# A change to a kernel

A Trainium2 kernel in raw Bass. Each change is traced through the code before it is run; then its result is given, and at the end why.

## The inputs

From the reference program:

~~~python
D_MODEL = 1024
BATCH = 1
SEQ = 512
DEPTH = 1
CONV_WIDTH = 512
CONV_KERNEL = 31
N_HEADS = 8
HEAD_K = 64
HEAD_V = 64
KEY_DIM = N_HEADS * HEAD_K
VAL_DIM = N_HEADS * HEAD_V
SHORT_CONV = 4
CHUNK = 64
N_GROUPS = 4
EXPERTS_PER_GROUP = 8
N_EXPERTS = N_GROUPS * EXPERTS_PER_GROUP
TOP_K = 2
D_EXPERT = 256
EPS = 1e-6
IN_SPLITS = (2 * CONV_WIDTH, KEY_DIM, KEY_DIM, VAL_DIM, VAL_DIM, N_HEADS, N_HEADS, D_MODEL, D_MODEL)
D_IN = 2 * CONV_WIDTH + 2 * KEY_DIM + 2 * VAL_DIM + 2 * N_HEADS + 2 * D_MODEL
kernel_name = 'hybrid_conformer_gdn_hiermoe'
_drawn_inputs = setup_inputs
def setup_inputs(seed: int = 0) -> dict:
    key = jax.random.key(seed)
    ks = jax.random.split(key, 24)
    L = DEPTH
    def nrm(k, shape, scale):
        return jax.random.normal(k, shape, dtype=jnp.float32) * scale
    def gain(k, shape):
        return 1.0 + 0.01 * jax.random.normal(k, shape, dtype=jnp.float32)
    dt = jnp.exp(jax.random.uniform(ks[12], (L, N_HEADS), minval=np.log(1e-3), maxval=np.log(1e-1)))
    return {
        'x': nrm(ks[0], (BATCH, SEQ, D_MODEL), 1.0),
        'norm_mix_gain': gain(ks[1], (L, D_MODEL)),
        'w_in': nrm(ks[2], (L, D_MODEL, D_IN), D_MODEL ** -0.5),
        'conv_dw_w': nrm(ks[3], (L, CONV_KERNEL, CONV_WIDTH), CONV_KERNEL ** -0.5),
        'conv_dw_b': nrm(ks[4], (L, CONV_WIDTH), 0.01),
        'conv_ln_gain': gain(ks[5], (L, CONV_WIDTH)),
        'conv_ln_bias': nrm(ks[6], (L, CONV_WIDTH), 0.01),
        'w_conv_out': nrm(ks[7], (L, CONV_WIDTH, D_MODEL), CONV_WIDTH ** -0.5),
        'gdn_conv_w': nrm(ks[8], (L, SHORT_CONV, 2 * KEY_DIM + VAL_DIM), SHORT_CONV ** -0.5),
        'gdn_a_log': jnp.log(jax.random.uniform(ks[9], (L, N_HEADS), minval=1.0, maxval=16.0)),
        'gdn_dt_bias': jnp.log(jnp.expm1(dt)),
        'gdn_norm_gain': gain(ks[10], (L, HEAD_V)),
        'w_gdn_out': nrm(ks[11], (L, VAL_DIM, D_MODEL), VAL_DIM ** -0.5),
        'w_out': nrm(ks[13], (L, D_MODEL, D_MODEL), D_MODEL ** -0.5),
        'norm_ffn_gain': gain(ks[14], (L, D_MODEL)),
        'w_router_group': nrm(ks[15], (L, D_MODEL, N_GROUPS), D_MODEL ** -0.5),
        'b_router_group': nrm(ks[16], (L, N_GROUPS), 0.01),
        'w_router_expert': nrm(ks[17], (L, D_MODEL, N_EXPERTS), D_MODEL ** -0.5),
        'b_router_expert': nrm(ks[18], (L, N_EXPERTS), 0.01),
        'w_expert_gate': nrm(ks[19], (L, N_EXPERTS, D_MODEL, D_EXPERT), D_MODEL ** -0.5),
        'w_expert_up': nrm(ks[20], (L, N_EXPERTS, D_MODEL, D_EXPERT), D_MODEL ** -0.5),
        'w_expert_down': nrm(ks[21], (L, N_EXPERTS, D_EXPERT, D_MODEL), D_EXPERT ** -0.5),
        'final_norm_gain': gain(ks[22], (D_MODEL,)),
    }
def setup_inputs(seed=0):
    import zlib
    import numpy as np
    out = dict(_drawn_inputs(seed))
    spreads = {}
    factors = {'norm_mix_gain': 3.958,
     'conv_dw_b': 3.702,
     'conv_ln_gain': 5.928,
     'conv_ln_bias': 6.505,
     'gdn_norm_gain': 3.866,
     'norm_ffn_gain': 3.301,
     'b_router_group': 5.264,
     'b_router_expert': 3.43,
     'final_norm_gain': 5.655}
    for name, (base, spread) in spreads.items():
        noise = np.random.default_rng([zlib.crc32(name.encode()), seed]).standard_normal(out[name].shape)
        drawn = base * np.exp(spread * noise) if base else spread * noise
        out[name] = __import__('jax').numpy.asarray(drawn.astype(out[name].dtype))
    for name, factor in factors.items():
        out[name] = (out[name] * factor).astype(out[name].dtype)
    return out
~~~

## The kernel

This version passes the check below. Parts that the changes do not touch are left out, as marked.

~~~python
from contextlib import ExitStack
# ... lines 2 to 7 stand in the diff
AX = mybir.AxisListType
P = 128
EPS = 1e-6
NEG = -1e30
class Signals:
    def __init__(self, nc, ctx):
        self.nc, self.ctx, self.sems, self.count = nc, ctx, {}, {}
    def __getitem__(self, name):
        if name not in self.sems:
            self.sems[name] = self.ctx.enter_context(self.nc.semaphore(name))
        return self.sems[name]
    def tell(self, ins, name, by=1):
# ... lines 20 to 26 stand in the diff
    CW = a["w_conv_out"].shape[1]
    TAPS = a["conv_dw_w"].shape[1]
    CF = CW // P
    H = a["gdn_a_log"].shape[1]
    VD = a["w_gdn_out"].shape[1]
    DK = VD // H
    NP = H // 2
    ST = a["gdn_conv_w"].shape[1]
    NG = a["w_router_group"].shape[2]
    NE = a["w_router_expert"].shape[2]
    EG = NE // NG
    DE = a["w_expert_gate"].shape[3]
    JE = DE // P
    HALF = 512
    NH2 = D // HALF
    WSLOT = KT * HALF
    ESLOT = 3 * KT * DE
    UN = 4
    LV = 7
    GRP = 4
    NR = NG + NE
    C_CONV, C_Q = 0, 2 * CW
    C_K, C_V, C_ZG = C_Q + VD, C_Q + 2 * VD, C_Q + 3 * VD
    C_AB = C_Q + 4 * VD
    C_GC, C_GD = C_AB + 2 * H, C_AB + 2 * H + D
    with ExitStack() as ctx:
        S = Signals(nc, ctx)
        tell = S.tell
        def wait(eng, name, n):
            if not isinstance(n, int) or n > 0:
# ... lines 57 to 63 stand in the diff
            top[0] += n
            assert top[0] <= ARENA, top[0]
            return top[0] - n
        def at(off, *shape):
            n = 1
            for s in shape:
                n *= s
            v = arena[:, off:off + n]
            if len(shape) == 1:
                return v
            names = "abcd"[:len(shape)]
            return v.rearrange(f"p ({' '.join(names)}) -> p {' '.join(names)}", **dict(zip(names[1:], shape[1:])))
        R_HT = take(KT * T)
        R_RING = take(3 * WSLOT)
        R_SIG = take(2 * KT * T)
        R_EXP = take(0)
        R_QK = take(2 * NP * T)
        R_VTOK = take(NT * VD)
        R_KDEC = take(NT * VD)
        R_QKT = take(H * T)
        R_U = take(H * T)
        R_ZG = take(NT * VD)
        assert top[0] - R_EXP >= 3 * ESLOT
# ... lines 87 to 104 stand in the diff
        vtok = at(R_VTOK, NT, VD)
        kdec = at(R_KDEC, NT, VD)
# ... lines 107 to 123 left out
        ident = at(take(P), P)
# ... lines 125 to 132 left out
        g1 = at(take(KT), KT)
        wab = at(take(KT * 2 * H), KT, 2 * H)
        absb = at(take(NT * 2 * H), NT, 2 * H)
        alog = at(take(H), H)
        dtb = at(take(H), H)
        gng = at(take(DK), DK)
# ... lines 139 to 141 left out
        beta, gt, y_sp, sp_a, sp_b, gcum, glast, eg, egl, kds, nk, nq, rk, rq, brk, brk2 = (tok() for _ in range(16))
# ... lines 143 to 146 left out
        ssq = tok()
        oss = at(take(NT * H), NT, H)
# ... lines 149 to 155 stand in the diff
        ysb = [at(R_RING + ESLOT + i * D, D) for i in range(2)]
        R_S2 = R_RING + 2 * WSLOT
# ... lines 158 to 184 left out
        zero = at(R_ZG, D)
        gath = [at(R_EXP + i * D, D) for i in range(2 * NT)]
        bank = [ctx.enter_context(nc.psum_tensor(f"bank{i}", [P, 512], F32))[:, :] for i in range(8)]
        def bc(ap, shape):
            return ap.to_broadcast(shape)
        def heads(v):
            return v.rearrange("p (h d) -> p h d", h=H)
        def per_head(s, c):
            return bc(s[:, c, :].unsqueeze(2), [P, H, DK])
# ... lines 194 to 200 stand in the diff
                  ("wgo", a["w_gdn_out"][0].rearrange("(f p) n -> p f n", p=P)),
# ... lines 202 to 207 stand in the diff
            used = [None] * 8
            nxt = [0]
            held = []
            def begin(name, freed_by, b=None):
                if b is None:
                    if nxt[0] % 8 in held:
                        nxt[0] += 1
                    b = nxt[0] % 8
                    nxt[0] += 1
                if used[b] is not None:
                    wait(pe, *used[b])
                used[b] = freed_by
                jobs[name] = [b, None, None]
                return bank[b]
            def end(ins, name, fam):
                n = tell(ins, fam)
# ... lines 224 to 230 stand in the diff
                    ins = pe.transpose(b[:, c * P:(c + 1) * P], xs[:, c, :].rearrange("p (q k) -> p k q", k=KT)[:, k, :],
                                       ident)
# ... lines 233 to 236 left out
            for i in range(CF):
                pe.transpose(b[:, i * NS:(i + 1) * NS], dwstage[0:NS, i * P:(i + 1) * P], ident[0:NS, 0:NS])
            for f in range(3 * NP):
# ... lines 240 to 264 stand in the diff
                    ins = pe.transpose(b[:, c * P:(c + 1) * P], src[:, p, c * P:(c + 1) * P], ident)
# ... lines 266 to 271 stand in the diff
            pe.matmul(b[:, 0:SC], triu, gt.rearrange("p a b -> p (a b)"), start=True, stop=True)
            ins = pe.matmul(b[:, SC:2 * SC], ones, gt.rearrange("p a b -> p (a b)"), start=True, stop=True)
# ... lines 274 to 280 left out
                proj("v", f, ("qkv", 2 * NP + f), ("pad_ready", 2 * NP + f + 1), "qkv_mm")
            for p in range(NP):
# ... lines 283 to 302 stand in the diff
                wait(pe, "gb_ready", h + 1)
# ... lines 304 to 316 left out
            for grp in range(H // GRP):
# ... lines 318 to 326 left out
                for lv in range(1, LV):
# ... lines 328 to 340 left out
                    for h in hh:
# ... lines 342 to 344 left out
                        last = lv == LV - 1
# ... lines 346 to 360 left out
                    for h in hh:
# ... lines 362 to 365 left out
                        for c in range(NT):
                            ins = pe.transpose(b[:, c * P:(c + 1) * P], Tm[:, q, c, :], ident)
# ... lines 368 to 376 stand in the diff
                if c > 0:
                    b = begin(("KS", c), ("st_ready", 2 * c - 1))
                    wait(pe, "S_ready", 2 * c)
# ... lines 380 to 386 stand in the diff
                wait(pe, "r_ready", c)
# ... lines 388 to 407 left out
                wait(pe, "qk_ready", NT * H)
                for h in range(H):
                    ins = pe.matmul(b[:, h * DK:(h + 1) * DK], qkT[:, h, c, :], vn[:, h * DK:(h + 1) * DK], start=True,
# ... lines 411 to 418 stand in the diff
                    ins = pe.transpose(b[:, p * P:(p + 1) * P], o_s[:, p * P:(p + 1) * P], ident)
                end(ins, ("oT", c), "oT_tr")
            b = begin("mean", ("xc_ready", CF))
            wait(pe, "dw_done", CF)
# ... lines 423 to 456 stand in the diff
                    wait(pe, "h2_ready", c + 1)
# ... lines 458 to 472 left out
            for c in range(NT):
# ... lines 474 to 485 stand in the diff
                    h2_tile(c - 1)
# ... lines 487 to 576 left out
        def ready(eng, name):
            b, fam, n = jobs[name]
            wait(eng, fam, n)
            return bank[b]
        @block.sync
        def _(sp):
# ... lines 583 to 585 left out
            sp.dma_start(g1, a["norm_mix_gain"][0].rearrange("(p k) -> p k", k=KT)).then_inc(S["ld_small"], 16)
            sp.dma_start(dwstage[0:TAPS, :], a["conv_dw_w"][0]).then_inc(S["ld_stage"], 16)
            for i, n in enumerate(("conv_dw_b", "conv_ln_gain", "conv_ln_bias")):
                sp.dma_start(dwstage[TAPS + i:TAPS + i + 1, :], a[n]).then_inc(S["ld_stage"], 16)
            sp.dma_start(gcstage[0:ST, :], a["gdn_conv_w"][0]).then_inc(S["ld_stage"], 16)
# ... lines 591 to 606 stand in the diff
            wgd = a["w_expert_gate"][0].rearrange("(g j) (p k) n -> g j p k n", j=UN, k=KT)
# ... lines 608 to 610 left out
            def expert(g, j):
# ... lines 612 to 631 stand in the diff
                sp.dma_start(hs[j][0:CAP, :], shv[0, j]).then_inc(S[f"ld_h{j}"], 16)
            with sp.Fori(1, NE // UN) as g:
                for j in range(UN):
                    e = g * UN + j
                    sp.wait_ge(S["ex_tr"], 2 * (e - UN) + 2)
                    sp.dma_start(hs[j][0:CAP, :], shv[g, j]).then_inc(S[f"ld_h{j}"], 16)
# ... lines 638 to 654 left out
        def _(gp):
            n_chain = [0]
            def link(ins):
                n_chain[0] += 1
                ins.then_inc(S["pool_chain"], 1)
                gp.wait_ge(S["pool_chain"], n_chain[0])
# ... lines 661 to 679 left out
            gp.wait_ge(S["consts"], 5)
# ... lines 681 to 685 left out
            gp.memset(Sst, 0.0).then_inc(S["consts"], 1)
# ... lines 687 to 698 stand in the diff
                    wait(gp, "G_mm", h - 1)
                gp.tensor_copy(gb[h % 2], bc(gt[:, :, h:h + 1], [P, NT, P])).then_inc(S["gb_ready"], 1)
            wait(gp, "ktok_copied", NP)
            wait(gp, "kds_ready", 1)
# ... lines 703 to 708 stand in the diff
            gbc(1)
            gp.wait_ge(S["ld_small"], 64)
            for c in range(NT):
# ... lines 712 to 717 stand in the diff
                for q in range(GRP):
# ... lines 719 to 722 left out
                    if grp > 0:
                        wait(gp, "X_mm", grp * (LV - 1) * GRP)
                    link(masked(h, 0, q, U[:, h, :, :]))
                    gp.tensor_tensor(U[:, h, :, :], bc(ident.unsqueeze(1), [P, NT, P]), U[:, h, :, :],
                                     ALU.subtract).then_inc(S["U0_ready"], 1)
                for lv in range(1, LV):
                    for q in range(GRP):
# ... lines 730 to 735 stand in the diff
            gp.dma_start(rbias[:, 0:NG], a["b_router_group"][0].partition_broadcast(P)).then_inc(S["ld_rbias"], 16)
            gp.dma_start(rbias[:, NG:NR], a["b_router_expert"][0].partition_broadcast(P)).then_inc(S["ld_rbias"], 16)
            gp.iota(desc, [[0, NT], [-1, NE]], NE, 0, allow_small_or_imprecise_dtypes=True).then_inc(S["rconst"], 1)
            gp.iota(descg, [[0, NT], [-1, NG]], NG, 0, allow_small_or_imprecise_dtypes=True).then_inc(S["rconst"], 1)
            gp.iota(iota_c, [[0, NT], [CAP, NE]], 0, 0, allow_small_or_imprecise_dtypes=True).then_inc(S["rconst"], 1)
            gp.wait_ge(S["idx_ready"], 1)
            gp.wait_ge(S["zeroed"], 16 * (NE * CAP // P))
# ... lines 743 to 758 left out
            for c in range(NT):
                for r in range(2):
                    gp.indirect_dma_start(out=gath[2 * c + r], out_offset=None, in_=sorted_y,
                                          in_offset=bass.IndirectOffsetOnAxis(ap=slot_idx[:, c, r, 1:2], axis=0),
                                          bounds_check=NE * CAP - 1, oob_is_err=False).then_inc(S[f"ld_y{c}"], 16)
        @block.scalar
        def _(act):
# ... lines 766 to 771 left out
            act.wait_ge(S["ss"], NT)
# ... lines 773 to 794 stand in the diff
                tell(act.activation(dst, cacc[f % 3], ACT.Silu), "silu_ready")
            def squares(name, n):
                src = ready(act, name)
                if n >= 2:
                    act.wait_ge(S["ss_done"], n - 1)
# ... lines 800 to 809 stand in the diff
            act.activation(kds, kds, ACT.Exp).then_inc(S["exps"], 1)
            act.activation(egl, glast, ACT.Exp).then_inc(S["exps"], 1)
# ... lines 812 to 827 left out
            act.activation(nq, ssq, ACT.Sqrt, scale=float(DK), bias=epsb64).then_inc(S["norms"], 1)
            for i in range(CF):
                src = ready(act, ("cb", i))
# ... lines 831 to 837 stand in the diff
                hh = range(grp * GRP, (grp + 1) * GRP)
                for h in hh:
                    act.wait_ge(S["diff_ready"], NT * (h + 1))
                    act.activation(dec[h % 2], dec[h % 2], ACT.Exp).then_inc(S["dec_ready"], 1)
# ... lines 842 to 854 left out
            act.wait_ge(S["U_ready"], H)
            act.wait_ge(S["D_mm"], H * (LV - 1))
            gates = [(g, m) for g in range(2) for m in range(KT)]
            def gate(upto):
# ... lines 859 to 874 stand in the diff
                act.activation(ors[:, c, :], oss[:, c, :], ACT.Sqrt, scale=1.0 / DK, bias=epsb).then_inc(S["ors"], 1)
# ... lines 876 to 893 stand in the diff
            def h2T_copy(c):
# ... lines 895 to 898 left out
            for c in range(NT):
# ... lines 900 to 904 left out
                act.activation(sm["ss2"][:, c:c + 1], sm["ss2"][:, c:c + 1], ACT.Sqrt, scale=1.0 / D,
                               bias=epsb).then_inc(S["rms2"], 1)
# ... lines 907 to 950 left out
            for c in range(NT):
# ... lines 952 to 956 left out
                act.activation(sm["r3"][:, c:c + 1], sm["ss3"][:, c:c + 1], ACT.Sqrt, scale=1.0 / D,
                               bias=epsb).then_inc(S["rms3"], 1)
        @block.vector
        def _(v):
            n_chain = [0]
            def link(ins):
                n_chain[0] += 1
                ins.then_inc(S["dve_chain"], 1)
                v.wait_ge(S["dve_chain"], n_chain[0])
            TT, TS, STT = v.tensor_tensor, v.tensor_scalar, v.scalar_tensor_tensor
# ... lines 967 to 969 left out
            link(v.reciprocal(sm["r1"], sm["ss1"]))
# ... lines 971 to 991 stand in the diff
                v.wait_ge(S["pad_ready"], f + 1)
                if f >= 3:
                    v.wait_ge(S["silu_ready"], f - 2)
                link(TS(cacc[f % 3], pad[f % 3][:, 0:T], par[:, w0:w0 + 1], None, ALU.mult))
                for t in range(1, ST):
                    ins = STT(out=cacc[f % 3], in0=pad[f % 3][:, t:t + T], scalar=par[:, w0 + t:w0 + t + 1],
                              in1=cacc[f % 3], op0=ALU.mult, op1=ALU.add)
                    if t < ST - 1:
# ... lines 1000 to 1010 stand in the diff
            tell(v.tensor_copy(glast.rearrange("p a b -> p (a b)"), b[:, SC:2 * SC]), "gcum_ready")
# ... lines 1012 to 1019 left out
            v.wait_ge(S["beta_ready"], 1)
# ... lines 1021 to 1063 left out
            for grp in range(H // GRP):
                hh = range(grp * GRP, (grp + 1) * GRP)
                for h in hh:
# ... lines 1067 to 1073 left out
                    kk = ready(v, ("KK", h))
# ... lines 1075 to 1122 left out
                            tell(v.tensor_copy(dst, src[rs, :, DK * r:DK * r + DK]), "S_ready")
# ... lines 1124 to 1316 left out
CAP = 96
def kernel(**inputs):
# ... lines 1319 to 1322 left out
    arrays, args = {}, {}
    for name in _INS:
        v = np.ascontiguousarray(inputs[name])
        arrays[f"in_{name}_dram"] = v
        args[name] = nc.dram_tensor(f"in_{name}_dram", v.shape, mybir.dt.from_np(v.dtype), kind="ExternalInput").ap()
    shape = inputs["x"].shape
    out = nc.dram_tensor("out_0_dram", shape, F32, kind="ExternalOutput").ap()
# ... lines 1330 to 1335 stand in the diff
~~~

## The check

Each version is built for the chip and then run in the instruction-level simulator with its race detector on. The run must end, and the outputs must be finite and agree with the reference within bounds. A version can fail by a data race, a semaphore race, a deadlock, NaN or inf, wrong values, a read of memory that it has not written, or a refusal by the build. The simulator fills memory that was never written with NaN and refuses most reads of bytes that still belong to an earlier tile. The race detector takes semaphore waits and drains, with what follows from them, as order. Queue order serves between TensorE's matmuls and transposes, except in the row-tile case below; on another engine it does not order a compute instruction's write after an earlier compute instruction's read, whatever the distance. It also counts as data races, when nothing orders them, two engines on one PSUM bank and 32-partition quadrant, reads included; two matmuls from different row tiles of one tiling mode into one bank and quadrant; and two Pool instructions in which different Q7 cores both read or both write the same 16 partitions, the cores being counted from each operand's start partition. A wait on an engine's compute instruction covers its earlier compute instructions. Most reads of SBUF or PSUM bytes last written under another tensor's name are refused, padding included.

## Change 1, to the kernel above

~~~diff
--- before.py
+++ after.py
@@ -2,6 +2,7 @@
 import concourse.bass as bass
 from concourse import mybir
 F32 = mybir.dt.float32
+FR = mybir.dt.float32r
 I32 = mybir.dt.int32
 ACT = mybir.ActivationFunctionType
 ALU = mybir.AluOpType
@@ -20,7 +21,7 @@
         ins.then_inc(self[name], by)
         self.count[name] = self.count.get(name, 0) + by
         return self.count[name]
-def hybrid_layer(nc, a, out, sorted_h, sorted_y, CAP):
+def hybrid_layer(nc, a, out, sorted_h, sorted_y, low_h, CAP):
     _, T, D = a["x"].shape
     KT = D // P
     NT = T // P
@@ -57,7 +58,6 @@
                 eng.wait_ge(S[name], n)
         top = [0]
         ARENA = 52800
-        arena = ctx.enter_context(nc.sbuf_tensor("arena", [P, ARENA], F32))
         slot_idx = ctx.enter_context(nc.sbuf_tensor("slot_idx", [P, NT, 2, 2], I32))
         flag_i = ctx.enter_context(nc.sbuf_tensor("flag_i", [1, 1], I32))
         def take(n):
@@ -87,18 +87,37 @@
         R_UP = take(CF * (T + TAPS - 1))
         R_ACC = take(CF * T)
         R_TMP = take(4 * T)
-        hT = at(R_HT, KT, T)
+        def parts(name, off, *shape):
+            n = 1
+            for d in shape:
+                n *= d
+            with ExitStack() as below:
+                if off > 0:
+                    below.enter_context(nc.sbuf_tensor(f"{name}_below", [P, off], F32))
+                v = below.enter_context(nc.sbuf_tensor(name, [P, n], FR))[:, :]
+            names = "abcd"[:len(shape)]
+            return v.rearrange(f"p ({' '.join(names)}) -> p {' '.join(names)}", **dict(zip(names[1:], shape[1:])))
+        h_hi = parts("h_hi", R_HT, KT, T)
+        h_lo = parts("h_lo", R_SIG + KT * T, KT, T)
+        WP = KT * P
+        NSL = 4
+        o_parts = [R_RING + 2 * WSLOT, R_RING + 2 * WSLOT + 2 * WP, R_U, R_U + 2 * WP]
+        w_hi = [parts(f"w_hi{i}", o, WP) for i, o in enumerate(o_parts)]
+        w_lo = [parts(f"w_lo{i}", o + WP, WP) for i, o in enumerate(o_parts)]
+        ab_hi = parts("ab_hi", R_ZG + D + T, KT, 2 * H)
+        ab_lo = parts("ab_lo", R_ZG + D + T + KT * 2 * H, KT, 2 * H)
+        arena = ctx.enter_context(nc.sbuf_tensor("arena", [P, ARENA], F32))
         x1 = at(R_HT, NT, D)
-        wring = [at(R_RING + i * WSLOT, KT, HALF) for i in range(3)]
         xs = at(R_SIG, NT, D)
-        dwstage = at(R_SIG + NT * D, CW)
-        gcstage = at(R_SIG + NT * D + CW, 3 * VD)
+        dwstage = at(R_KDEC, CW)
+        gcstage = at(R_VTOK, 3 * VD)
+        abT = at(R_ZG + D, T)
         vT = at(R_SIG, NP, T)
         Tm = at(R_SIG, GRP, NT, P)
         Xm = at(R_SIG + GRP * T, GRP, NT, P)
         MT = at(R_SIG + 2 * GRP * T, GRP, NT, P)
         BT = at(R_SIG + 3 * GRP * T, GRP, NT, P)
-        sig = [at(R_SIG, KT, T), at(R_SIG + KT * T, KT, T)]
+        sig = [at(R_SIG, KT, T), at(R_QKT, KT, T)]
         yT = sig[0]
         kT = at(R_QK, NP, T)
         qT = at(R_QK + NP * T, NP, T)
@@ -149,7 +168,7 @@
         ors = at(take(NT * H), NT, H)
         sm = {n: at(take(NT), NT) for n in ("ss1", "r1", "ss2", "r2", "ss3", "r3", "gm", "gs", "gp", "m1", "m2", "w1",
                                             "w2", "tt", "p1", "p2", "s1", "s2", "v1", "v2", "ix", "mx")}
-        eslot = [R_EXP + i * ESLOT for i in (1, 2, 0)] + [R_RING]
+        eslot = [R_EXP + i * ESLOT for i in (1, 0, 2)] + [R_RING]
         wg = [at(o, KT, DE) for o in eslot]
         wu = [at(o + KT * DE, KT, DE) for o in eslot]
         wd = [at(o + 2 * KT * DE, JE, D) for o in eslot]
@@ -194,7 +213,7 @@
         jobs = {}
         win = a["w_in"][0].rearrange("(p k) n -> p k n", k=KT)
         chunks = [("k", win[:, :, C_K:C_K + VD]), ("q", win[:, :, C_Q:C_Q + VD]), ("v", win[:, :, C_V:C_V + VD]),
-                  ("cb", win[:, :, CW:2 * CW]), ("ca", win[:, :, 0:CW]), ("zg", win[:, :, C_ZG:C_ZG + VD]),
+                  ("glu0", None), ("glu1", None), ("zg", win[:, :, C_ZG:C_ZG + VD]),
                   ("gc0", win[:, :, C_GC:C_GC + HALF]), ("gc1", win[:, :, C_GC + HALF:C_GC + D]),
                   ("gd0", win[:, :, C_GD:C_GD + HALF]), ("gd1", win[:, :, C_GD + HALF:C_GD + D]),
                   ("wco", a["w_conv_out"][0].rearrange("(f p) n -> p f n", p=P)),
@@ -202,6 +221,33 @@
                   ("wo0", a["w_out"][0].rearrange("(k p) n -> p k n", p=P)[:, :, 0:HALF]),
                   ("wo1", a["w_out"][0].rearrange("(k p) n -> p k n", p=P)[:, :, HALF:D])]
         cidx = {n: i for i, (n, _) in enumerate(chunks)}
+        NWIN = cidx["wco"]
+        NPC = WSLOT // WP
+        place, arrived = {}, {}
+        for n in range(NWIN):
+            loads = 16 * (n // 2 + 1) + (16 if n >= cidx["glu0"] else 0)
+            place[n], arrived[n] = R_RING + (n % 2) * WSLOT, (f"ld_w{n % 2}", loads)
+        place[cidx["wco"]], arrived[cidx["wco"]] = R_QK, ("ld_w2", 16)
+        place[cidx["wgo"]], arrived[cidx["wgo"]] = R_RING, ("ld_w0", 16 * (NWIN // 2 + 2))
+        place[cidx["wo0"]], arrived[cidx["wo0"]] = R_RING + WSLOT, ("ld_w1", 16 * (NWIN // 2 + 2))
+        place[cidx["wo1"]], arrived[cidx["wo1"]] = R_U, ("ld_w2", 32)
+        FIRST_GATE = cidx["gc0"] * NPC
+        def pslot(s):
+            return s % NSL if s < FIRST_GATE else s % 2
+        def raw(s):
+            w = at(place[s // NPC], KT, HALF)
+            i = s % NPC
+            if s // NPC == cidx["zg"]:
+                return w[:, i * KT // NPC:(i + 1) * KT // NPC, :]
+            return w[:, :, i * P:(i + 1) * P]
+        def as_raw(v, s):
+            return v.rearrange("p (k n) -> p k n", n=HALF if s // NPC == cidx["zg"] else P)
+        def lo_done(s):
+            return ("w_lo_v", s + 1) if s < NPC else ("w_lo_p", s - NPC + 1)
+        def slot_user(s):
+            if s < NSL:
+                return None
+            return s - NSL if s < FIRST_GATE else (s - 4 if s < FIRST_GATE + 2 else s - 2)
         block = ctx.enter_context(nc.Block())
         @block.tensor
         def _(pe):
@@ -224,7 +270,7 @@
                 jobs[name][1:] = [fam, n]
             wait(pe, "consts", 2)
             for k in range(KT):
-                b = begin(("hT", k), ("hT_act" if k % 2 == 0 else "hT_dve", k // 2 + 1))
+                b = begin(("hT", k), ("h_lo", k + 1))
                 for c in range(NT):
                     if k == 0:
                         wait(pe, "xs_ready", c + 1)
@@ -240,25 +286,28 @@
                 o = CF * NS + f * ST
                 ins = pe.transpose(b[:, o:o + ST], gcstage[0:ST, f * P:(f + 1) * P], ident[0:ST, 0:ST])
             end(ins, "par", "setup_mm")
-            wait(pe, "hT_act", KT // 2)
-            wait(pe, "hT_dve", KT // 2)
-            b = begin("ab", ("setup_ready", 2))
-            wait(pe, "ld_ab", 16)
-            for c in range(NT):
-                for k in range(KT):
-                    ins = pe.matmul(b[:, c * 2 * H:(c + 1) * 2 * H], hT[:, k, c * P:(c + 1) * P], wab[:, k, :],
-                                    start=(k == 0), stop=(k == KT - 1))
-            end(ins, "ab", "setup_mm")
+            def split_product(o, w_parts, x_parts, first, last):
+                (wh, wl), (xh, xl) = w_parts, x_parts
+                pe.matmul(o, wh, xh, start=first, stop=False)
+                pe.matmul(o, wh, xl, start=False, stop=False)
+                return pe.matmul(o, wl, xh, start=False, stop=last)
+            b = begin("abT", ("h_hi", KT + 2))
+            wait(pe, "h_lo", KT)
+            wait(pe, "h_lo", KT + 1)
+            for k in range(KT):
+                ins = split_product(b[0:2 * H, :], (ab_hi[:, k, :], ab_lo[:, k, :]), (h_hi[:, k, :], h_lo[:, k, :]),
+                                    k == 0, k == KT - 1)
+            end(ins, "abT", "setup_mm")
             def proj(chunk, f, name, freed_by, fam):
                 b = begin(name, freed_by)
-                n = cidx[chunk]
-                wait(pe, f"ld_w{n % 3}", 16 * (n // 3 + 1))
+                s = cidx[chunk] * NPC + f
+                wait(pe, *lo_done(s))
+                wh, wl = (as_raw(w[pslot(s)], s) for w in (w_hi, w_lo))
                 for k in range(KT):
-                    ins = pe.matmul(b[:], wring[n % 3][:, k, f * P:(f + 1) * P], hT[:, k, :], start=(k == 0),
-                                    stop=(k == KT - 1))
+                    ins = split_product(b[:], (wh[:, k, :], wl[:, k, :]), (h_hi[:, k, :], h_lo[:, k, :]), k == 0,
+                                        k == KT - 1)
                 end(ins, name, fam)
-                if f == NP - 1:
-                    jobs[("w", n)] = (fam, S.count[fam])
+                jobs[("w", s)] = (fam, S.count[fam])
             def tok_tr(src, p, name, freed_by, fam):
                 b = begin(name, freed_by)
                 for c in range(NT):
@@ -266,6 +315,13 @@
                 end(ins, name, fam)
             for f in range(NP):
                 proj("k", f, ("qkv", f), ("pad_ready", f + 1), "qkv_mm")
+                if f == 0:
+                    b = begin("ab", ("setup_ready", 2))
+                    wait(pe, "h_hi", KT + 2)
+                    for c in range(NT):
+                        ins = pe.transpose(b[:, c * 2 * H:(c + 1) * 2 * H], abT[0:2 * H, c * P:(c + 1) * P],
+                                           ident[0:2 * H, 0:2 * H])
+                    end(ins, "ab", "setup_mm")
             b = begin("gcum", ("gcum_ready", 2))
             wait(pe, "g_ready", 1)
             wait(pe, "consts", 7)
@@ -283,20 +339,27 @@
                 wait(pe, "silu_ready", NP + p + 1)
                 tok_tr(qT, p, ("qtok", p), ("sq_ready", NP + p + 1), "tok_tr")
             for f in range(CF):
-                proj("cb", f, ("cb", f), ("glu_sig", f + 1), "glu_mm")
-                proj("ca", f, ("ca", f), ("glu_ready", f + 1), "glu_mm")
+                proj("glu0", 2 * f, ("ca", f), ("glu_ready", f + 1), "glu_mm")
+                proj("glu0", 2 * f + 1, ("cb", f), ("glu_sig", f + 1), "glu_mm")
             for p in range(NP):
                 wait(pe, "silu_ready", 2 * NP + p + 1)
                 tok_tr(vT, p, ("vtok", p), ("vtok_ready", p + 1), "vtok_tr")
-            n = cidx["zg"]
-            wait(pe, f"ld_w{n % 3}", 16 * (n // 3 + 1))
-            for c in range(NT):
-                b = begin(("zg", c), ("zg_silu", c + 1))
-                for k in range(KT):
-                    ins = pe.matmul(b[:], hT[:, k, c * P:(c + 1) * P], wring[n % 3][:, k, :], start=(k == 0),
-                                    stop=(k == KT - 1))
-                end(ins, ("zg", c), "zg_mm")
-            jobs[("w", n)] = ("zg_mm", NT)
+            zb = [begin(("zg", c), ("zg_silu", c + 1)) for c in range(NT)]
+            for i in range(NPC):
+                s = cidx["zg"] * NPC + i
+                wait(pe, *lo_done(s))
+                wh, wl = (as_raw(w[pslot(s)], s) for w in (w_hi, w_lo))
+                for c in range(NT):
+                    cs = slice(c * P, (c + 1) * P)
+                    for kk in range(KT // NPC):
+                        k = i * KT // NPC + kk
+                        ins = split_product(zb[c][:], (h_hi[:, k, cs], h_lo[:, k, cs]), (wh[:, kk, :], wl[:, kk, :]),
+                                            k == 0, k == KT - 1)
+                    if i == NPC - 1:
+                        end(ins, ("zg", c), "zg_mm")
+                if i < NPC - 1:
+                    jobs[("w", s)] = ("zg_mm", tell(ins, "zg_mm"))
+            jobs[("w", s)] = ("zg_mm", S.count["zg_mm"])
             def prep(h):
                 t, r = h // 2, slice(DK * (h % 2), DK * (h % 2) + DK)
                 b = begin(("G", h), ("diff_ready", NT * (h + 1)))
@@ -368,9 +431,9 @@
                         end(ins, ("TT", h, lv), "gram_mm")
             gates = [(g, m) for g in range(2) for m in range(KT)]
             def gate():
-                if not gates:
-                    return
                 g, m = gates.pop(0)
+                if len(gates) == 2 * KT - 1:
+                    wait(pe, "ld_hlo", 16)
                 proj(f"g{'cd'[g]}{m // NP}", m % NP, ("gate", g, m), ("gate_ready", g * KT + m + 1), "gate_mm")
             for c in range(NT):
                 cs = slice(c * P, (c + 1) * P)
@@ -380,7 +443,6 @@
                     for p in range(NP):
                         ins = pe.matmul(b[:, p * P:(p + 1) * P], kT[:, p, cs], Sst[:, p, :], start=True, stop=True)
                     end(ins, ("KS", c), "scan_mm")
-                    gate()
                 b = begin(("VN", c), ("vn_ready", c + 1))
                 wait(pe, "U_ready", H)
                 wait(pe, "vtok_ready", NP)
@@ -411,8 +473,6 @@
                                     stop=True)
                 end(ins, ("OV", c), "OV_mm")
                 gate()
-                if c > 0:
-                    gate()
                 b = begin(("oT", c), ("oT_ready", c + 1))
                 wait(pe, "og_ready", c + 1)
                 for p in range(NP):
@@ -423,34 +483,34 @@
             for i in range(CF):
                 ins = pe.matmul(b[:], mean_w, acc[:, i, :], start=(i == 0), stop=(i == CF - 1))
             end(ins, "mean", "scan_mm")
-            while gates:
-                gate()
+            gate()
+            gate()
             b = begin("var", ("sd_ready", 1))
             for i in range(CF):
                 wait(pe, "lsq_ready", i + 1)
                 ins = pe.matmul(b[:], mean_w, lsq[i % 2], start=(i == 0), stop=(i == CF - 1))
                 tell(ins, "var_mm")
             jobs["var"][1:] = ["var_mm", CF]
+            while gates:
+                gate()
             n = cidx["wco"]
-            wait(pe, f"ld_w{n % 3}", 16 * (n // 3 + 1))
+            wait(pe, *arrived[n])
             wait(pe, "u_ready", CF)
-            wco = at(R_RING + (n % 3) * WSLOT, CF, D)
+            wco = at(place[n], CF, D)
             for m in range(KT):
                 b = begin(("yc", m), ("yc_ready", m + 1))
                 for f in range(CF):
                     ins = pe.matmul(b[:], wco[:, f, m * P:(m + 1) * P], acc[:, f, :], start=(f == 0), stop=(f == CF - 1))
                 end(ins, ("yc", m), "yc_mm")
-            jobs[("w", n)] = ("yc_mm", KT)
             n = cidx["wgo"]
-            wait(pe, f"ld_w{n % 3}", 16 * (n // 3 + 1))
+            wait(pe, *arrived[n])
             wait(pe, "oT_ready", NT)
-            wgo = at(R_RING + (n % 3) * WSLOT, NP, D)
+            wgo = at(place[n], NP, D)
             for m in range(KT):
                 b = begin(("yd", m), ("yd_ready", m + 1))
                 for f in range(NP):
                     ins = pe.matmul(b[:], wgo[:, f, m * P:(m + 1) * P], oT[:, f, :, :], start=(f == 0), stop=(f == NP - 1))
                 end(ins, ("yd", m), "yd_mm")
-            jobs[("w", n)] = ("yd_mm", KT)
             def h2_tile(c):
                 for half in range(2):
                     b = begin(("h2T", c, half), ("h2T_ready", 2 * c + half + 1))
@@ -474,12 +534,12 @@
                 for hf in range(NH2):
                     n = cidx[f"wo{hf}"]
                     if c == 0:
-                        wait(pe, f"ld_w{n % 3}", 16 * (n // 3 + 1))
+                        wait(pe, *arrived[n])
                     b = begin(("wo", c, hf), ("x1_ready", c * NH2 + hf + 1))
                     for m in range(KT):
                         if hf == 0 and c == 0:
                             wait(pe, "y_ready", m + 1)
-                        ins = pe.matmul(b[:], yT[:, m, c * P:(c + 1) * P], wring[n % 3][:, m, :], start=(m == 0),
+                        ins = pe.matmul(b[:], yT[:, m, c * P:(c + 1) * P], at(place[n], KT, HALF)[:, m, :], start=(m == 0),
                                         stop=(m == KT - 1))
                     end(ins, ("wo", c, hf), "wo_mm")
                 if c > 0:
@@ -591,16 +651,37 @@
             sp.dma_start(wab, win[:, :, C_AB:C_AB + 2 * H]).then_inc(S["ld_ab"], 16)
             def load(n):
                 src = chunks[n][1]
-                dst = at(R_RING + (n % 3) * WSLOT, src.shape[1], src.shape[2])
-                if n >= 3:
-                    wait(sp, *jobs[("w", n - 3)])
-                sp.dma_start(dst, src).then_inc(S[f"ld_w{n % 3}"], 16)
+                if src is None:
+                    w = at(place[n], KT, 2, 2, P)
+                    for side in range(2):
+                        o = C_CONV + side * CW + (n - cidx["glu0"]) * 2 * P
+                        sp.dma_start(w[:, :, :, side, :], win[:, :, o:o + 2 * P].rearrange("p k (f n) -> p k f n", n=P))\
+                            .then_inc(S[arrived[n][0]], 16)
+                    return
+                sp.dma_start(at(place[n], src.shape[1], src.shape[2]), src).then_inc(S[arrived[n][0]], 16)
             load(0)
-            sp.dma_start(alog, a["gdn_a_log"][0].partition_broadcast(P)).then_inc(S["ld_small"], 16)
-            sp.dma_start(dtb, a["gdn_dt_bias"][0].partition_broadcast(P)).then_inc(S["ld_small"], 16)
-            sp.dma_start(gng, a["gdn_norm_gain"][0].partition_broadcast(P)).then_inc(S["ld_small"], 16)
-            for n in range(1, 12):
+            load(1)
+            for dst, name in ((alog, "gdn_a_log"), (dtb, "gdn_dt_bias"), (gng, "gdn_norm_gain")):
+                sp.dma_start(dst, a[name][0].partition_broadcast(P)).then_inc(S["ld_small"], 16)
+            zeros = list(range(NE * CAP // P))
+            wait(sp, "consts", 7)
+            for n in range(2, NWIN):
+                if n == 4:
+                    wait(sp, "h_lo", KT)
+                    sp.dma_start(low_h, h_lo.rearrange("p k n -> p (k n)").bitcast(F32)).then_inc(S["st_hlo"], 16)
+                for i in zeros[:8]:
+                    sp.dma_start(sorted_h[i * P:(i + 1) * P, :], zero).then_inc(S["zeroed"], 16)
+                zeros = zeros[8:]
+                wait(sp, *lo_done((n - 1) * NPC - 1))
                 load(n)
+            wait(sp, *jobs[("QS", NT - 1)][1:])
+            load(cidx["wco"])
+            wait(sp, *lo_done((cidx["gd0"] + 1) * NPC - 1))
+            load(cidx["wgo"])
+            wait(sp, *lo_done((cidx["gd1"] + 1) * NPC - 1))
+            load(cidx["wo0"])
+            wait(sp, *arrived[cidx["wco"]])
+            load(cidx["wo1"])
             wait(sp, "gate_mm", 2 * KT)
             for c in range(NT):
                 sp.dma_start(x1[:, c, :], xv[c]).then_inc(S[f"ld_x{c}"], 16)
@@ -612,20 +693,15 @@
                 sp.dma_start(wg[j], wgd[g, j]).then_inc(S[f"ld_e{j}"], 16)
                 sp.dma_start(wu[j], wud[g, j]).then_inc(S[f"ld_e{j}"], 16)
                 sp.dma_start(wd[j], wdd[g, j]).then_inc(S[f"ld_e{j}"], 16)
-            for n in (12, 13):
-                load(n)
-            wait(sp, "OV_mm", NT)
-            wait(sp, "og_ready", NT)
-            wait(sp, "S_ready", 2 * (NT - 1))
-            for j in range(2):
-                expert(0, j)
-            wait(sp, *jobs[("w", cidx["wgo"])])
             sp.dma_start(gain2, a["norm_ffn_gain"][0].partition_broadcast(P)).then_inc(S["ld_part2"], 16)
             sp.dma_start(gain3, a["final_norm_gain"].partition_broadcast(P)).then_inc(S["ld_part2"], 16)
             sp.dma_start(wr[:, :, 0:NG], a["w_router_group"][0].rearrange("(p k) n -> p k n", k=KT)).then_inc(S["ld_part2"], 16)
             sp.dma_start(wr[:, :, NG:NR], a["w_router_expert"][0].rearrange("(p k) n -> p k n", k=KT)).then_inc(S["ld_part2"], 16)
+            wait(sp, "y_ready", KT)
+            expert(0, 0)
+            expert(0, 1)
+            wait(sp, "wo_mm", 2 * NT)
             expert(0, 2)
-            wait(sp, "wo_mm", 2 * NT)
             expert(0, 3)
             wait(sp, "scattered", 16 * 2 * NT)
             for j in range(UN):
@@ -687,12 +763,14 @@
             for i in range(3):
                 link(gp.memset(pad[i][:, 0:ST - 1], 0.0))
             gp.memset(zero, 0.0).then_inc(S["consts"], 1)
-            gp.wait_ge(S["consts"], 7)
             for i in range(CF):
                 gp.memset(upad[:, i, 0:TAPS - 1], 0.0).then_inc(S["upad_zero"], 1)
-            gp.wait_ge(S["g_ready"], 1)
-            for i in range(NE * CAP // P):
-                gp.dma_start(sorted_h[i * P:(i + 1) * P, :], zero).then_inc(S["zeroed"], 16)
+            def lo_part(s):
+                gp.wait_ge(S["w_hi"], s + 1)
+                gp.tensor_tensor(as_raw(w_lo[pslot(s)], s), raw(s), as_raw(w_hi[pslot(s)], s).bitcast(F32), ALU.subtract)\
+                    .then_inc(S["w_lo_p"], 1)
+            for s in range(NPC, 4 * NPC):
+                lo_part(s)
             gp.wait_ge(S["g_ready"], 1)
             def gbc(h):
                 if h >= 2:
@@ -703,6 +781,8 @@
             for c in range(NT):
                 gp.tensor_tensor(heads(kdec[:, c, :]), heads(kdec[:, c, :]), per_head(kds, c), ALU.mult)\
                     .then_inc(S["kdec_ready"], 1)
+            for s in range(4 * NPC, FIRST_GATE):
+                lo_part(s)
             gp.wait_ge(S["ss_done"], 2 * NP)
             gp.wait_ge(S["glu_ready"], CF)
             gbc(0)
@@ -712,6 +792,8 @@
                 wait(gp, "zg_silu", c + 1)
                 gp.tensor_tensor(heads(zgs[:, c, :]), heads(zgs[:, c, :]),
                                  bc(gng.unsqueeze(1), [P, H, DK]), ALU.mult).then_inc(S["zg_ready"], 1)
+            for s in range(FIRST_GATE, FIRST_GATE + 2):
+                lo_part(s)
             def masked(h, lv, q, buf):
                 return gp.tensor_tensor(buf, MT[:, q, :, :], bc(lmask[:, lv, :].unsqueeze(1), [P, NT, P]), ALU.mult)
             for grp in range(H // GRP):
@@ -730,6 +812,12 @@
                         h = grp * GRP + q
                         wait(gp, "X_mm", (grp * (LV - 1) + lv - 2) * GRP + q + 1 if lv > 1 else grp * (LV - 1) * GRP)
                         masked(h, lv, q, BT[:, q, :, :]).then_inc(S["BT_ready"], 1)
+            wait(gp, "st_hlo", 16)
+            wait(gp, "X_mm", H * (LV - 1))
+            gp.wait_ge(S["BT_ready"], H * (LV - 1))
+            gp.dma_start(h_lo.rearrange("p k n -> p (k n)"), low_h).then_inc(S["ld_hlo"], 16)
+            for s in range(FIRST_GATE + 2, NWIN * NPC):
+                lo_part(s)
             gp.wait_ge(S["u_ready"], CF)
             gp.wait_ge(S["og_ready"], NT)
             gp.wait_ge(S["oT_tr"], NT)
@@ -773,22 +861,34 @@
             act.wait_ge(S["eps_ready"], 1)
             act.activation(sm["ss1"], sm["ss1"], ACT.Sqrt, scale=1.0 / D, bias=epsb).then_inc(S["norms"], 1)
             act.wait_ge(S["ld_small"], 64)
-            for k in range(0, KT, 2):
-                tell(act.activation(hT[:, k, :], ready(act, ("hT", k))[:], ACT.Copy, scale=g1[:, k:k + 1]), "hT_act")
-            act.wait_ge(S["ld_small"], 64)
-            act.activation(alog, alog, ACT.Exp).then_inc(S["sp"], 1)
-            act.wait_ge(S["y_sp"], 1)
-            act.activation(sp_a, y_sp, ACT.Abs).then_inc(S["sp"], 1)
-            act.wait_ge(S["sp"], 2)
-            act.activation(sp_a, sp_a, ACT.Exp, scale=-1.0).then_inc(S["sp"], 1)
-            act.wait_ge(S["sp"], 3)
-            act.activation(sp_a, sp_a, ACT.Ln, bias=1.0).then_inc(S["sp"], 1)
-            act.activation(beta, absb[:, :, 0:H], ACT.Sigmoid).then_inc(S["beta_ready"], 1)
+            for k in range(KT):
+                tell(act.activation(h_hi[:, k, :], ready(act, ("hT", k))[:], ACT.Copy, scale=g1[:, k:k + 1]), "h_hi")
+            def hi_part(s):
+                wait(act, *arrived[s // NPC])
+                if slot_user(s) is not None:
+                    wait(act, *jobs[("w", slot_user(s))])
+                act.activation(as_raw(w_hi[pslot(s)], s), raw(s), ACT.Copy).then_inc(S["w_hi"], 1)
+            act.wait_ge(S["ld_ab"], 16)
+            act.activation(ab_hi, wab, ACT.Copy).then_inc(S["h_hi"], 1)
+            for s in range(NSL):
+                hi_part(s)
+            tell(act.activation(abT[0:2 * H, :], ready(act, "abT")[0:2 * H, :], ACT.Copy), "h_hi")
+            def softplus():
+                act.wait_ge(S["ld_small"], 64)
+                act.activation(alog, alog, ACT.Exp).then_inc(S["sp"], 1)
+                act.wait_ge(S["y_sp"], 1)
+                act.activation(sp_a, y_sp, ACT.Abs).then_inc(S["sp"], 1)
+                act.wait_ge(S["sp"], 2)
+                act.activation(sp_a, sp_a, ACT.Exp, scale=-1.0).then_inc(S["sp"], 1)
+                act.wait_ge(S["sp"], 3)
+                act.activation(sp_a, sp_a, ACT.Ln, bias=1.0).then_inc(S["sp"], 1)
+                act.activation(beta, absb[:, :, 0:H], ACT.Sigmoid).then_inc(S["beta_ready"], 1)
             def pad_copy(f):
                 src = ready(act, ("qkv", f))
                 if f >= 3:
                     act.wait_ge(S["tap_done"], f - 2)
                 tell(act.activation(pad[f % 3][:, ST - 1:], src[:], ACT.Copy), "pad_ready")
+                hi_part(f + NSL)
             def silu_out(f):
                 dst = (kT, qT, vT)[f // NP][:, f % NP, :]
                 act.wait_ge(S["tap_done"], f + 1)
@@ -800,10 +900,11 @@
                 tell(act.activation(sq[n % 2], src.rearrange("p (c h d) -> p c h d", c=NT, h=2), ACT.Square), "sq_ready")
                 return src
             for f in range(NP + 1):
-                if f < NP + 1:
-                    pad_copy(f)
+                pad_copy(f)
                 if f > 0:
                     silu_out(f - 1)
+                if f == 1:
+                    softplus()
             act.wait_ge(S["gcum_ready"], 2)
             act.wait_ge(S["gdiff"], 1)
             act.activation(eg, gcum, ACT.Exp).then_inc(S["exps"], 1)
@@ -831,7 +932,11 @@
                 if i >= 2:
                     act.wait_ge(S["glu_ready"], i - 1)
                 tell(act.activation(sgl[i % 2], src[:], ACT.Sigmoid), "glu_sig")
+                for j in range(2):
+                    hi_part(3 * NPC + 2 * i + j + NSL)
             act.wait_ge(S["zeroed"], 16 * (NE * CAP // P))
+            hi_part(FIRST_GATE)
+            hi_part(FIRST_GATE + 1)
             for c in range(NT):
                 tell(act.activation(zgs[:, c, :], ready(act, ("zg", c))[:], ACT.Silu), "zg_silu")
             for grp in range(H // GRP):
@@ -859,16 +964,15 @@
                 while gates and len(gates) > 2 * KT - upto:
                     g, m = gates.pop(0)
                     tell(act.activation(sig[g][:, m, :], ready(act, ("gate", g, m))[:], ACT.Sigmoid), "gate_ready")
+                    s = FIRST_GATE + 2 + g * KT + m
+                    if s < NWIN * NPC:
+                        hi_part(s)
             done = [0]
             def more(n):
                 done[0] += n
                 gate(done[0])
             for c in range(NT):
-                if c > 0:
-                    more(1)
                 more(2)
-                if c > 0:
-                    more(1)
                 act.wait_ge(S["o_ready"], c + 1)
                 act.activation(rbuf, o_t, ACT.Square).then_inc(S["osq"], 1)
                 act.wait_ge(S["oss"], c + 1)
@@ -876,18 +980,20 @@
                 src = ready(act, ("oT", c))
                 tell(act.activation(oTc[c], src.rearrange("p (f n) -> p f n", f=NP), ACT.Copy),
                      "oT_ready")
-            more(2 * KT)
+            more(2)
             for i in range(CF):
                 act.wait_ge(S["xc_ready"], i + 1)
                 if i >= 2:
                     act.wait_ge(S["var_mm"], i - 1)
                 act.activation(lsq[i % 2], acc[:, i, :], ACT.Square).then_inc(S["lsq_ready"], 1)
             tell(act.activation(lnv, ready(act, "var")[:], ACT.Sqrt, bias=epsb), "sd_ready")
+            more(2)
             for i in range(CF):
                 act.wait_ge(S["xn_ready"], i + 1)
                 o = i * (TAPS + 3)
                 act.activation(acc[:, i, :], acc[:, i, :], ACT.Silu, scale=par[:, o + TAPS + 1:o + TAPS + 2],
                                bias=par[:, o + TAPS + 2:o + TAPS + 3]).then_inc(S["u_ready"], 1)
+            more(2 * KT)
             junk = at(o2, D)
             act.wait_ge(S["yc_mm"], KT)
             act.wait_ge(S["yd_ready"], KT)
@@ -971,21 +1077,19 @@
             for c in range(NT):
                 TS(xs[:, c, :], xs[:, c, :], sm["r1"][:, c:c + 1], None, ALU.mult).then_inc(S["xs_ready"], 1)
             v.wait_ge(S["ld_small"], 64)
-            for k in range(1, KT, 2):
-                tell(TS(hT[:, k, :], ready(v, ("hT", k))[:], g1[:, k:k + 1], None, ALU.mult), "hT_dve")
+            for k in range(KT):
+                src = ready(v, ("hT", k))
+                v.wait_ge(S["h_hi"], k + 1)
+                tell(STT(out=h_lo[:, k, :], in0=src[:], scalar=g1[:, k:k + 1], in1=h_hi[:, k, :].bitcast(F32),
+                         op0=ALU.mult, op1=ALU.subtract), "h_lo")
+            v.wait_ge(S["h_hi"], KT + 1)
+            TT(ab_lo, wab, ab_hi.bitcast(F32), ALU.subtract).then_inc(S["h_lo"], 1)
+            for s in range(NPC):
+                v.wait_ge(S["w_hi"], s + 1)
+                TT(as_raw(w_lo[pslot(s)], s), raw(s), as_raw(w_hi[pslot(s)], s).bitcast(F32), ALU.subtract)\
+                    .then_inc(S["w_lo_v"], 1)
             NS = TAPS + 3
             tell(v.tensor_copy(par, ready(v, "par")[:, 0:par.shape[1]]), "setup_ready")
-            tell(v.tensor_copy(absb.rearrange("p a b -> p (a b)"), ready(v, "ab")[:, 0:NT * 2 * H]), "setup_ready")
-            v.wait_ge(S["setup_ready"], 2)
-            v.wait_ge(S["ld_small"], 64)
-            tell(TT(y_sp, absb[:, :, H:2 * H], bc(dtb.unsqueeze(1), [P, NT, H]), ALU.add), "y_sp")
-            v.wait_ge(S["y_sp"], 1)
-            link(TS(sp_b, y_sp, 0.0, None, ALU.max))
-            v.wait_ge(S["sp"], 4)
-            link(TT(sp_b, sp_b, sp_a, ALU.add))
-            v.wait_ge(S["sp"], 1)
-            link(TS(sp_b, sp_b, -1.0, None, ALU.mult))
-            TT(gt, sp_b, bc(alog.unsqueeze(1), [P, NT, H]), ALU.mult).then_inc(S["g_ready"], 1)
             def conv(f):
                 ff = (NP, 0, 2 * NP)[f // NP] + f % NP
                 w0 = CF * NS + ff * ST
@@ -1000,11 +1104,24 @@
                         link(ins)
                     else:
                         tell(ins, "tap_done")
+            v.wait_ge(S["consts"], 7)
+            v.wait_ge(S["setup_ready"], 1)
+            conv(0)
+            tell(v.tensor_copy(absb.rearrange("p a b -> p (a b)"), ready(v, "ab")[:, 0:NT * 2 * H]), "setup_ready")
+            v.wait_ge(S["setup_ready"], 2)
+            v.wait_ge(S["ld_small"], 64)
+            tell(TT(y_sp, absb[:, :, H:2 * H], bc(dtb.unsqueeze(1), [P, NT, H]), ALU.add), "y_sp")
+            v.wait_ge(S["y_sp"], 1)
+            link(TS(sp_b, y_sp, 0.0, None, ALU.max))
+            v.wait_ge(S["sp"], 4)
+            link(TT(sp_b, sp_b, sp_a, ALU.add))
+            v.wait_ge(S["sp"], 1)
+            link(TS(sp_b, sp_b, -1.0, None, ALU.mult))
+            TT(gt, sp_b, bc(alog.unsqueeze(1), [P, NT, H]), ALU.mult).then_inc(S["g_ready"], 1)
             def sumsq(n, dst, p):
                 v.wait_ge(S["sq_ready"], n + 1)
                 tell(v.tensor_reduce(dst[:, :, 2 * p:2 * p + 2], sq[n % 2], AX.X, ALU.add), "ss_done")
-            v.wait_ge(S["consts"], 7)
-            for f in range(NP):
+            for f in range(1, NP):
                 conv(f)
             b = ready(v, "gcum")
             tell(v.tensor_copy(gcum.rearrange("p a b -> p (a b)"), b[:, 0:SC]), "gcum_ready")
@@ -1330,6 +1447,7 @@
     ne = inputs["w_router_expert"].shape[2]
     sorted_h = nc.dram_tensor("sorted_h", (ne * CAP, shape[2]), F32, kind="Internal").ap()
     sorted_y = nc.dram_tensor("sorted_y", (ne * CAP, shape[2]), F32, kind="Internal").ap()
-    hybrid_layer(nc, args, out, sorted_h, sorted_y, CAP)
+    low_h = nc.dram_tensor("low_h", (P, shape[2] // P * shape[1]), F32, kind="Internal").ap()
+    hybrid_layer(nc, args, out, sorted_h, sorted_y, low_h, CAP)
     r = run_bass_kernel_spmd(nc, [arrays], core_ids=[0])
     return r.results[0]["out_0_dram"]
~~~

### Trace

**Step 1. The hunks in order.**
- FR dtype. A `low_h` argument.
- `arena` is now allocated after `slot_idx`, `flag_i` and the `parts` tensors.
- `parts`: `h_hi` at R_HT, `h_lo` at R_SIG+4096, `w_hi/w_lo` 0,1 in ring slot 2, 2,3 in R_U, `ab_hi/ab_lo` in R_ZG.
- `dwstage` moves to R_KDEC, `gcstage` to R_VTOK, `sig[1]` to R_QKT, and `abT` is new.
- `eslot` order becomes 1,0,2. Chunks cb, ca become glu0, glu1, with tables `place`, `arrived`, `pslot`, `slot_user`, `lo_done`.
- PE: three-product projections, `abT`, a four-bank zg, fewer gates in the scan, new arrival waits.
- SP: loads, zeros, the `low_h` store, later expert loads.
- Pool: `lo_part`, `ld_hlo`. ACT: `h_hi`, `hi_part`, softplus moved. DVE: `h_lo`, `ab_lo`, `w_lo_v`, conv(0) first.

**Step 2. Do sizes and names agree?** KT=8, T=512, NT=4, WP=1024, WSLOT=4096, H*T=4096. Parts 0,1 fill ring slot 2 and parts 2,3 fill R_U. `ab_lo` ends at 1024+512+256=1792 of 2048. Each FR buffer is written and read under its own name, and `bitcast(F32)` keeps it. `xs` takes R_SIG..+4096, below `h_lo`. No overlap among these.

**Step 3. Load counts.** `ld_w1`: n=1 gives 16, n=3 gives two DMAs, 48, and the formula gives 32+16=48. n=4 on `ld_w0`: 32+32=64, formula 48+16. n=9: 96. wgo and wo0: 112, formula 16*(5+2)=112. wco 16, wo1 32 on `ld_w2`. Reloading n waits `lo_done((n-1)*NPC-1)`, the last part of chunk n-2: for n=2 it is `w_lo_v`>=4, for n=3 `w_lo_p`>=4. Two glu DMAs share a semaphore, but only the full count is awaited.

**Step 4. Part slots.** s=0..3 have no former user, s=4..23 use s-4, s=24,25 use 20,21, s=26 uses 24. These match `pslot`. `hi_part` waits for the PE job of that user, and `lo_part` waits `w_hi` s+1, so `w_lo` is also free. For zg, i<3 tells 1..3, then the four `end` calls give 4..7. No instruction gets two increments.

**Step 5. Can the first phase stall?** ACT does hi 0..3 after `ab_hi`, and DVE does lo 0..3 before `par`. PE projects k0, then transposes `abT` (`h_hi` 10). ACT does pad 0, pad 1, silu 0 (needs conv(0)), then softplus. DVE does conv(0), absb, y_sp, then waits `sp` 4. Every link is produced earlier. Pool's lo 4..15 run up to pad_copy(11) before `gbc`. The `kdec` scaling that follows has no printed waiter before v's projections. This closes as far as the lines show.

**Step 6. Gates.** The old ACT total for c>0 is 4 per c, so one PE `gate()` lies in 388-407. Now PE does 2 per c, 8 in all, and ACT does `more(2)` four times. After mean, PE does gates 8,9 and ACT `more(2)`; var follows, then the rest. `hi_part(26+i)` follows gate i. Gate 8 uses s=32, chunk 8, whose load needs lo 27, made after gate 1. Chunk 9 needs lo 31, after gate 5. No cycle.

**Step 7. PSUM reads.** ACT and DVE both read the bank of `("hT",k)`. DVE has `v.wait_ge(S["h_hi"], k + 1)`, so ACT has finished, and the bank is freed by `h_lo` k+1. The zg banks carry one group each.

**Step 8. sig[1] and late loads.** Gate g=1 first reaches ACT after `oT` of c=3, which follows OV, the last printed `qkT` reader. wco goes over kT and qT after QS of c=3. wgo follows lo 35 and wo0 follows lo 39. wo1 over R_U comes later still, and lo 39 needs gate 13, after the scan. Experts 0 and 1 wait `y_ready`, 2 and 3 wait `wo_mm`. Where `oT`, `pad` and `cacc` lie is left out, so any overlap there cannot be judged.

**Step 9. U over parts 2,3.** Pool waits `zg_silu` 4 before its first U write, so every zg matmul is complete. Closed.

**Step 10. The `h_lo` round trip.** SP issues, at n==4 after `h_lo`>=8, `sp.dma_start(low_h, h_lo...bitcast(F32)).then_inc(S["st_hlo"], 16)`. It reads R_SIG+4096..+8192. FR read as F32 is no cast. The reload is issued from Pool, and the Trainium skill's DMA page allows a cast only there. Pool waits `st_hlo`, X_mm 48 and BT_ready 48 first, and PE waits `ld_hlo` 16 at its first gate. DRAM order and the reload are closed.

**Step 11. Who overwrites `h_lo` in between?** MT = R_SIG+2*GRP*T = R_SIG+4096 and BT = R_SIG+6144, exactly the bytes of `h_lo`. Pool's loop runs `masked(h, lv, q, BT[:, q, :, :])`, first with grp=0, lv=1, q=0, and that loop precedes `wait(gp, "st_hlo", 16)`. The MT writer is unseen, but `st_hlo` is a new semaphore and the whole diff has a single wait on it. Is PE's reading closed? Yes: PE work for MT follows zg. Is the DMA's reading closed?

**Step 12. Any indirect order?** SP never waits for the store; it goes on to zeros and load(4). ACT waits `zeroed` 384, and the last eight zero stores were issued after the `low_h` store on the same queue. That is another DMA's semaphore. The Trainium skill's DMA page says completion is not FIFO per issuing engine, though within one queue of one SDMA engine a later descriptor's completion implies an earlier one's reads are done. On silicon that may well protect the bytes. The stated check takes semaphore waits as order, and none covers `st_hlo`. The SBUF read by the store and the writes of MT and BT are therefore unordered in the printed code.

**Step 13. Weighing.** Counts, slots and gate pacing hold. The one open place is the `low_h` store's read of `h_lo` against MT and BT writes, with the only `st_hlo` wait placed after them. It holds on every schedule unless the detector credits later DMAs on the same queue. The forecast is a data race; a pass remains possible through that credit.

Verdict before the run: it fails with a data race (chance of passing: 42 in 100).

### Result

The version passed the check.

## Why change 1 passed

A near version failed with a semaphore race:

~~~text
SemaphoreRace: PE (I-2521) waits for semaphore $158 ld_w2 >= 16, which can be met by SP (I-3651) (incremented it to 16) and also by SP (I-3656) (incremented it to 32): on hardware the wait may pass after either.
~~~

From that version to this one:

~~~diff
--- before.py
+++ after.py
@@ -681,4 +681,5 @@
             wait(sp, *lo_done((cidx["gd1"] + 1) * NPC - 1))
             load(cidx["wo0"])
+            wait(sp, *arrived[cidx["wco"]])
             load(cidx["wo1"])
             wait(sp, "gate_mm", 2 * KT)
@@ -697,5 +698,5 @@
             sp.dma_start(wr[:, :, 0:NG], a["w_router_group"][0].rearrange("(p k) n -> p k n", k=KT)).then_inc(S["ld_part2"], 16)
             sp.dma_start(wr[:, :, NG:NR], a["w_router_expert"][0].rearrange("(p k) n -> p k n", k=KT)).then_inc(S["ld_part2"], 16)
-            wait(sp, "yd_ready", KT)
+            wait(sp, "y_ready", KT)
             expert(0, 0)
             expert(0, 1)
~~~

`ld_w2` is shared by two loads: `place[cidx["wco"]], arrived[cidx["wco"]] = R_QK, ("ld_w2", 16)` and wo1's `("ld_w2", 32)`. PE waits `arrived` of wco at 16. The message's rule is that a wait must not be meetable by an increment that it did not count, unless that increment is ordered after the wait or after the increments that the wait counted. Without `wait(sp, *arrived[cidx["wco"]])`, SP issues `load(cidx["wo1"])` with nothing showing that wco's load has completed. The message names exactly that: PE's wait for `ld_w2 >= 16` met by I-3651 or I-3656. The added wait puts wco's completion before wo1's issue.

The DMA page supports this for the chip: two DMAs in flight on one semaphore can fill each other's count, so wco could be read half landed.

The other differing line, `y_ready` for `yd_ready`, concerns when the expert loads may start. The message does not mention it.

The other risk is the `low_h` store, whose source MT and BT later overwrite. Pool's `wait(gp, "st_hlo", 16)` comes after its BT writes. The printed indirect cover is ACT's wait for every `zeroed` increment before `zg_silu`, on which Pool waits. The last zero stores follow the `low_h` store on SP's queue, and within one queue of one DMA engine a later packet's write comes after an earlier packet's read; both stores cover 128 partitions, which spreads each over the same 16 DMA engines. That the detector credited this is likely; no run isolates it.

The trace in hindsight. Steps 12 and 13 went wrong. Step 12 found the chain, "ACT waits `zeroed` 384, and the last eight zero stores were issued after the `low_h` store on the same queue", then set it aside as "another DMA's semaphore". It assumed the detector gives no credit for it. The check says it takes waits "with what follows from them", and the DMA page says an earlier descriptor in one queue of one DMA engine has finished reading when a later one completes. Only a read needed protecting here.

Step 13's claim that the race would hold on every schedule rested on that assumption.

Step 3 is also thin. It listed "wco 16, wo1 32 on `ld_w2`" and checked totals, but did not ask whether wo1 could be in flight before wco's load had completed. The line `wait(sp, *arrived[cidx["wco"]])` closes that and was never quoted. Step 8 placed wo1 only by the scan.

To carry over. When a change puts two DMA loads on one semaphore and a wait asks for the first count, not only the full count, check that the second is issued only after the first count is reached or after the wait for it has passed. When a DMA's source is overwritten later, check whether a waited-for later DMA on the same queue, spread over the same DMA engines, already covers the earlier read.
